# A change to a kernel

A Trainium2 kernel in raw Bass. Each change is traced through the code before it is run; then its result is given, and at the end why.

## The inputs

From the reference program:

~~~python
D_MODEL = 1024
BATCH = 1
SEQ = 1024
DEPTH = 1
D_MIX = D_MODEL
C_CONV = D_MIX // 2
V_HEAD = 64
N_HEADS = (D_MIX - C_CONV) // V_HEAD
QK_NOPE = 64
QK_ROPE = 32
QK_HEAD = QK_NOPE + QK_ROPE
Q_LORA = D_MODEL // 4
KV_LORA = D_MODEL // 8
CONV_K = 31
CONV_PAD = CONV_K // 2
D_FF = 256 * ((8 * D_MODEL // 3 + 255) // 256)
N_MOD = 9
W_IN_COLS = 2 * C_CONV + Q_LORA + KV_LORA + QK_ROPE
ROPE_THETA = 10000.0
Q_BLOCK = 128
EPS = 1e-6
kernel_name = "hybrid_conv_mla_macaron_adaln_encoder"
_drawn_inputs = setup_inputs
def setup_inputs(seed: int = 0) -> dict:
    key = jax.random.key(seed)
    ks = jax.random.split(key, 24)
    def w(k, shape, fan_in):
        return jax.random.normal(k, shape, jnp.float32) * (fan_in ** -0.5)
    def gain(k, shape):
        return 1.0 + 0.01 * jax.random.normal(k, shape, jnp.float32)
    def bias(k, shape):
        return 0.01 * jax.random.normal(k, shape, jnp.float32)
    L = DEPTH
    return {
        "x": jax.random.normal(ks[0], (BATCH, SEQ, D_MODEL), jnp.float32),
        "c": jax.random.normal(ks[1], (BATCH, D_MODEL), jnp.float32),
        "positions": jnp.broadcast_to(jnp.arange(SEQ, dtype=jnp.int32), (BATCH, SEQ)),
        "w_ada": w(ks[2], (L, D_MODEL, N_MOD * D_MODEL), D_MODEL),
        "b_ada": bias(ks[3], (L, N_MOD * D_MODEL)),
        "ffn1_wg": w(ks[4], (L, D_MODEL, D_FF), D_MODEL),
        "ffn1_wu": w(ks[5], (L, D_MODEL, D_FF), D_MODEL),
        "ffn1_wd": w(ks[6], (L, D_FF, D_MODEL), D_FF),
        "w_in": w(ks[7], (L, D_MODEL, W_IN_COLS), D_MODEL),
        "g_q_lat": gain(ks[8], (L, Q_LORA)),
        "g_kv_lat": gain(ks[9], (L, KV_LORA)),
        "w_q_up": w(ks[10], (L, Q_LORA, N_HEADS * QK_HEAD), Q_LORA),
        "w_kv_up": w(ks[11], (L, KV_LORA, N_HEADS * (QK_NOPE + V_HEAD)), KV_LORA),
        "g_q_head": gain(ks[12], (L, QK_HEAD)),
        "g_k_head": gain(ks[13], (L, QK_HEAD)),
        "conv_w": w(ks[14], (L, CONV_K, 1, C_CONV), CONV_K),
        "conv_b": bias(ks[15], (L, C_CONV)),
        "g_conv_ln": gain(ks[16], (L, C_CONV)),
        "b_conv_ln": bias(ks[17], (L, C_CONV)),
        "w_out": w(ks[18], (L, D_MIX, D_MODEL), D_MIX),
        "ffn2_wg": w(ks[19], (L, D_MODEL, D_FF), D_MODEL),
        "ffn2_wu": w(ks[20], (L, D_MODEL, D_FF), D_MODEL),
        "ffn2_wd": w(ks[21], (L, D_FF, D_MODEL), D_FF),
        "g_final": gain(ks[22], (L, D_MODEL)),
    }
def setup_inputs(seed=0):
    import zlib
    import numpy as np
    out = dict(_drawn_inputs(seed))
    spreads = {}
    factors = {'b_ada': 4.855,
     'g_q_lat': 8.0,
     'g_kv_lat': 8.0,
     'g_q_head': 8.0,
     'g_k_head': 8.0,
     'conv_b': 8.0,
     'g_conv_ln': 8.0,
     'b_conv_ln': 8.0,
     'g_final': 5.628}
    for name, (base, spread) in spreads.items():
        noise = np.random.default_rng([zlib.crc32(name.encode()), seed]).standard_normal(out[name].shape)
        drawn = base * np.exp(spread * noise) if base else spread * noise
        out[name] = __import__('jax').numpy.asarray(drawn.astype(out[name].dtype))
    for name, factor in factors.items():
        out[name] = (out[name] * factor).astype(out[name].dtype)
    return out
~~~

## The kernel

This version passes the check below. Parts that the changes do not touch are left out, as marked.

~~~python
from contextlib import ExitStack
import numpy as np
import concourse.bass as bass
from concourse import mybir
from concourse.alu_op_type import AluOpType as ALU
ACT = mybir.ActivationFunctionType
AX_X = mybir.AxisListType.X
F32 = mybir.dt.float32
F32R = mybir.dt.float32r
I32 = mybir.dt.int32
P = 128
HALF = 512
EPS = 1e-6
HI, LO = 0, 1
PASSES = ((HI, HI), (HI, LO), (LO, HI))
def build(nc, A, out):
    D = A["x"].shape[2]
    S = A["x"].shape[1]
# ... lines 19 to 21 left out
    NH = S // HALF
# ... lines 23 to 29 left out
    QK = A["g_q_head"].shape[1]
    NHD = A["w_q_up"].shape[2] // QK
# ... lines 32 to 50 left out
    with ExitStack() as ctx:
        def sem(name):
            return ctx.enter_context(nc.semaphore(name))
# ... lines 54 to 67 left out
        ident = sb("ident", [P, P])
        ones = sb("ones", [P, P])
# ... lines 70 to 72 left out
        V_LG, V_LB = V_CB + CC, V_CB + 2 * CC
# ... lines 74 to 82 left out
        negmax = sb("negmax", [P, 2, THALF])
        NZ = W_IN_L // 2
# ... lines 85 to 113 left out
        PT, R3m, XS, _xs4, ada_first, _xs5, third_c, T2, T3, wl, czh, czl, qkT, _x4, mixT = region(
# ... lines 115 to 128 left out
        BLOCK_KC = ((0, 1), (2, 3, 4), (5, 6, 7))
# ... lines 130 to 151 left out
        ps = ctx.enter_context(nc.psum_tensor("ps", [P, 8, HALF], F32))
        MISC = 7
# ... lines 154 to 249 left out
        z_turned, z_hi, z_lo = sem("z_turned"), sem("z_hi"), sem("z_lo")
        up_scaled, up_hi, up_lo, up_mm, up_out = (sem(n) for n in ("up_scaled", "up_hi", "up_lo", "up_mm", "up_out"))
        qk_sq, kn_out, qk_sum_t, qk_sum, qk_mean, qk_rstd, rope = (sem(n) for n in (
            "qk_sq", "kn_out", "qk_sum_t", "qk_sum", "qk_mean", "qk_rstd", "rope"))
        grot_in, dve_step, cs_ok, tap0, rot_step = sem("grot_in"), sem("dve_step"), sem("cs_ok"), sem("tap0"), sem("rot_step")
        conv = sem("conv")
# ... lines 256 to 262 stand in the diff
        wo_in, wo_scaled, wo_hi, wo_lo = [sem("wo_in0"), sem("wo_in1")], sem("wo_scaled"), sem("wo_hi"), sem("wo_lo")
        mix_hi, mix_lo, mix_mm, mix_added = sem("mix_hi"), sem("mix_lo"), sem("mix_mm"), sem("mix_added")
        gfin_in, o_ok = sem("gfin_in"), sem("o_ok")
        def sp_load_gu(e, f, w, g):
            if not (isinstance(g, int) and g == 0):
                e.wait_ge(*f.gu_lo(g * (2 * CPG)))
            e.dma_start(rawg[:], w[0][:, :, bass.ds(g * GW, GW)]).then_inc(f.g_in.sem, 16)
            e.dma_start(rawu[:], w[1][:, :, bass.ds(g * GW, GW)]).then_inc(f.u_in.sem, 16)
        def act_hi_gu(e, f, g, c, gate_free, ms=(0, 1)):
            for m in ms:
# ... lines 273 to 276 left out
                e.activation(W1[:, c, m, HI], raw[:, :, c * P:(c + 1) * P], ACT.Copy).then_inc(f.gu_hi.sem, 1)
        def dve_lo_gu(e, f, g, c, m):
            raw = (rawg, rawu)[m]
            e.wait_ge(*f.gu_hi(g * (2 * CPG) + (2 * c + m + 1)))
            e.tensor_tensor(W1[:, c, m, LO], raw[:, :, c * P:(c + 1) * P], W1[:, c, m, HI].bitcast(F32),
                            ALU.subtract).then_inc(f.gu_lo.sem, 1)
# ... lines 283 to 350 left out
        def dve_first_sum(e, f, n, s):
            a11, a12, a21, a22 = (quadrant(FIRST_M, c, j) for c in range(2) for j in range(2))
            a, b, op, need = ((a21, a22, ALU.add, 0), (summed(0), a11, ALU.subtract, 1), (a12, summed(1), ALU.subtract, 2),
                              (a11, a21, ALU.subtract, 0))[s]
# ... lines 355 to 360 left out
        def pool_sums(e, f, n, M):
# ... lines 362 to 365 left out
            for s, (a, b, op, need, freed) in enumerate(((a21, a22, ALU.add, 0, K_P5), (summed(0), a11, ALU.subtract, 1, K_P6),
                                                         (a12, summed(1), ALU.subtract, 2, K_P3),
# ... lines 368 to 373 left out
        def act_left_hi(e, f, M, k):
# ... lines 375 to 383 left out
            e.activation(ring[:, n % RING, HI], src, ACT.Copy).then_inc(f.w_hi.sem, 1)
        def dve_left_lo(e, f, M, k):
# ... lines 386 to 388 left out
            e.tensor_tensor(ring[:, n % RING, LO], src, ring[:, n % RING, HI].bitcast(F32), ALU.subtract).then_inc(f.w_lo.sem, 1)
# ... lines 390 to 411 left out
        def act_first(e, f, M):
# ... lines 413 to 417 left out
            e.activation(tmp[:, M % 2], ps[:, product_bank(M, K_P1)], ACT.Copy).then_inc(f.w_first.sem, 1)
# ... lines 419 to 465 left out
        def pool_hidden_sums(e, f, n, g, parts):
# ... lines 467 to 471 left out
            if 0 in parts:
# ... lines 473 to 475 left out
                e.tensor_tensor(base[:, 5], HID[:, Q11], HID[:, Q12], ALU.subtract).then_inc(f.s_sum.sem, 1)
# ... lines 477 to 480 left out
                e.tensor_tensor(base[:, 6], HID[:, Q12], HID[:, Q11], ALU.subtract).then_inc(f.s_sum.sem, 1)
            if 1 in parts:
# ... lines 483 to 486 left out
                e.tensor_tensor(base[:, 7], HID[:, Q21], base[:, 6], ALU.subtract).then_inc(f.s_sum.sem, 1)
# ... lines 488 to 558 left out
        def sp_load_right(e, f, w, to, c, half, g0, g1, part):
            rows = w[2].rearrange("p (g c) n -> p g c n", c=CPG)[:, g0:g1, c, half * HALF:(half + 1) * HALF]
            e.dma_start(to, rows).then_inc(f.r_in[part].sem, 16)
        def act_cut(e, f, n):
# ... lines 563 to 568 left out
            e.activation(pair(f, n)[:, 0, HI], left_raw(n), ACT.Copy).then_inc(f.cut_hi.sem, 1)
            wait_right(e, f, n)
            e.activation(pair(f, n)[:, 1, HI], right_raw(n), ACT.Copy).then_inc(f.cut_hi.sem, 1)
# ... lines 572 to 576 left out
        def dve_t1(e, f, g):
            e.wait_ge(*f.r_in[3 + wd_part(g)](16))
            e.tensor_tensor(wd11(g), wd12(g), wd11(g), ALU.subtract).then_inc(f.b_sum.sem, 1)
        def dve_t3(e, f, g):
            e.wait_ge(*f.r_in[3 + wd_part(g)](32))
            e.tensor_tensor(wd12(g), wd22(g), wd12(g), ALU.subtract).then_inc(f.b_sum.sem, 1)
        def dve_t2(e, f, g):
            e.wait_ge(*f.b_sum(t1_made(g)))
            e.tensor_tensor(wd11(g), wd22(g), wd11(g), ALU.subtract).then_inc(f.b_sum.sem, 1)
        def dve_t4(e, f, g):
            e.wait_ge(*f.b_sum(t2_made(g)))
            e.tensor_tensor(wd11(g), wd21(g), wd11(g), ALU.subtract).then_inc(f.b_sum.sem, 1)
# ... lines 589 to 592 left out
        def act_p1(e, f, t):
            e.wait_ge(*f.step_mm(GROUPS))
            e.activation(ub(t), bank_of(J_P1, t), ACT.Copy).then_inc(f.p_first.sem, 1)
# ... lines 596 to 727 left out
        def act_scale_row(e, n, t):
            e.wait_ge(rms_inv, n.tiles + t + 1)
            e.activation(n.rows(t), H[:, t], ACT.Copy, scale=stat[:, 2 * NT + t:2 * NT + t + 1]).then_inc(scaled, 1)
        def act_norm(e, n, shift, scale, ready, before_unit, before_rows, before_second=None):
# ... lines 732 to 754 left out
        def dve_t(e, n, p):
            b11, x12, x22, b21 = t_source(n, p)
            done = n.t_forms + 4 * p
            e.tensor_tensor(b11, x12, b11, ALU.subtract).then_inc(t_add, 1)
            e.wait_ge(t_add, done + 1)
            e.tensor_tensor(x12, x22, x12, ALU.subtract).then_inc(t_add, 1)
            e.wait_ge(t_add, done + 2)
            e.tensor_tensor(x22, x22, b11, ALU.subtract).then_inc(t_add, 1)
            e.wait_ge(t_add, done + 3)
            e.tensor_tensor(b21, b21, x22, ALU.subtract).then_inc(t_add, 1)
        def act_hi_t(e, n, p):
            for i, (to, src) in enumerate(zip(T_ORDER, t_source(n, p))):
                e.wait_ge(t_add, n.t_forms + 4 * p + i + 1)
                e.activation(to[:, HI, p], src, ACT.Copy).then_inc(t_hi, 1)
        def dve_lo_t(e, n, p):
            for i, (to, src) in enumerate(zip(T_ORDER, t_source(n, p))):
                e.wait_ge(t_hi, n.t_forms + 4 * p + i + 1)
                e.tensor_tensor(to[:, LO, p], src, to[:, HI, p].bitcast(F32), ALU.subtract).then_inc(t_lo, 1)
        BY_FORM = (2, 1, 0, 3)
        def act_hi_late(e, n, i):
            for p in (2, 3):
                e.wait_ge(t_add, n.t_forms + 4 * p + i + 1)
                e.activation(T_ORDER[i][:, HI, p], t_source(n, p)[i], ACT.Copy).then_inc(t_hi, 1)
# ... lines 778 to 807 left out
        def act_modulate(e, n, shift, scale, u):
# ... lines 809 to 812 left out
            e.activation(modulated_at(n, u), ps[:, n.banks[h][i % len(n.banks[h])]], ACT.Identity,
                         bias=modc[:, shift * KC + kc:shift * KC + kc + 1],
                         scale=modc[:, scale * KC + kc:scale * KC + kc + 1]).then_inc(modulated, 1)
        def dve_cut_x(e, n, units):
            for u in units:
# ... lines 818 to 823 left out
                e.tensor_tensor(lo, src, hi.bitcast(F32), ALU.subtract).then_inc(x_lo, 1)
# ... lines 825 to 868 left out
        def pe_block_sum(e, st):
# ... lines 870 to 873 left out
            for v in range(2):
                for j, kc in enumerate(BLOCK_KC[st]):
                    at = (v * len(BLOCK_KC[st]) + j) * P
# ... lines 877 to 894 left out
        def pe_gate1_half(e, h):
# ... lines 896 to 900 left out
            e.matmul(ps[:, MISC], ones[:], ada_acc[:, h * HALF:(h + 1) * HALF], start=True, stop=True).then_inc(acc_used, 1)
# ... lines 902 to 910 left out
        def dve_ada_column(e, v):
            e.wait_ge(acc_used, 2 * v)
            cols = slice(v * KC, (v + 1) * KC)
            e.tensor_tensor(modc[:, cols], ps[:, MISC, 0:KC], vect[:, cols], ALU.add).then_inc(mod_ok, 1)
        def dve_gate1_row(e, h):
            e.wait_ge(acc_used, 2 * G1 + h - 1)
            half = grow[:, h * HALF:(h + 1) * HALF]
            e.tensor_tensor(half, ps[:, MISC], half, ALU.add).then_inc(col_half, 1)
        def dve_row_diag(e, v, row=grow):
            e.tensor_tensor(row[:].rearrange("p (k j) -> p k j", k=KC), ident[:].unsqueeze(1).broadcast_to([P, KC, P]),
                            modc[:, v * KC:(v + 1) * KC].unsqueeze(2).broadcast_to([P, KC, P]), ALU.mult).then_inc(row_src, 1)
# ... lines 922 to 941 left out
        def sp_ffn(e, f, w, rows):
# ... lines 943 to 954 left out
            if f is fs[0]:
                e.wait_ge(*f.gu_mm(4))
                e.dma_start(grow[:], A["b_ada"][:, G1 * D:(G1 + 1) * D].broadcast_to([P, D])).then_inc(g1_in, 16)
# ... lines 958 to 1034 left out
        def act_hi_x(e, n, u):
            h, i, kc = n.place(u)
            e.wait_ge(modulated, n.units + u + 1)
            e.activation(x_form(h, kc, HI), modulated_at(n, u), ACT.Copy).then_inc(x_hi, 1)
        def dve_lo_x(e, n, u):
            h, i, kc = n.place(u)
            e.wait_ge(x_hi, n.units + u + 1)
            e.tensor_tensor(x_form(h, kc, LO), modulated_at(n, u), x_form(h, kc, HI).bitcast(F32), ALU.subtract).then_inc(x_lo, 1)
        def act_start(e, f, n):
# ... lines 1044 to 1046 left out
            def weights(c, m):
                e.wait_ge(*(f.g_in, f.u_in)[m](16))
                e.activation(W1[:, c, m, HI], (rawg, rawu)[m][:, :, c * P:(c + 1) * P], ACT.Copy).then_inc(f.gu_hi.sem, 1)
# ... lines 1050 to 1095 left out
        def dve_start(e, f, n):
            def weights(m, c):
                e.wait_ge(*f.gu_hi(CPG * m + c + 1))
                e.tensor_tensor(W1[:, c, m, LO], (rawg, rawu)[m][:, :, c * P:(c + 1) * P], W1[:, c, m, HI].bitcast(F32),
                                ALU.subtract).then_inc(f.gu_lo.sem, 1)
# ... lines 1101 to 1112 left out
            e.tensor_scalar(gains[0:QK, 0:1], gains[0:QK, 0:1], float(QK) ** -0.5, None, ALU.mult).then_inc(vec_ok, 1)
# ... lines 1114 to 1321 left out
        NU = 2 * NH
        TURNS = NHD // 2
        AUG = QK + 1
        def at(i, m):
            return (i + m // NU, m % NU)
        def pe_max(e, i, m, p, start=False):
            i, m = at(i, m)
            hp, h = divmod(m, NH)
            t = h * THALF + p
            if p == 0:
                e.wait_ge(qk_lo, i * 8 + (hp * 4 + 3 + h))
            if not start:
                e.wait_ge(s_max, i * 16 + (m * 4 + p))
            elif p >= 2:
                e.wait_ge(s_max, p - 1)
            for b in range(NH):
                mm = e.matmul(ps[:, b + (2 * (p % 2) if start else 0)], qkT[0:QK, hp, 0, HI, t * P:(t + 1) * P],
                              qkT[0:QK, hp, 1, HI, b * HALF:(b + 1) * HALF], start=True, stop=True)
            mm.then_inc(max_mm, 1)
        def dve_max(e, i, m, p, start=False):
            i, m = at(i, m)
            e.wait_ge(max_mm, i * 16 + (m * 4 + p + 1))
            b = 2 * (p % 2) if start else 0
            e.tensor_reduce(negmax[:, m % 2, p:p + 1], ps[:, b:b + NH].rearrange("p b k -> p (b k)"), AX_X, ALU.max,
                            negate=True).then_inc(s_max, 1)
        def pe_max_row(e, i, m, first=False):
# ... lines 1348 to 1376 stand in the diff
                kt = 2 * p + b
                for k, (x, y) in enumerate(PASSES):
                    mm = e.matmul(ps[:, 2 + 2 * (p % 2) + b], qkT[0:AUG, hp, 1, x, kt * P:(kt + 1) * P],
                                  qkT[0:AUG, hp, 0, y, h * HALF:(h + 1) * HALF], start=(k == 0), stop=(k == 2))
            mm.then_inc(s_mm, 1)
        def act_exp(e, i, m, p):
# ... lines 1383 to 1387 left out
        def pe_pv(e, i, m, p):
            hp = (m - 1) % NU // NH
            if p == 0:
                e.wait_ge(s_exp, i * 16 + m * 4)
                if m % NH == 1:
                    e.wait_ge(v_ok, i * 2 + (hp + 1))
                if not (isinstance(i, int) and i == 0 and m == 1):
                    e.wait_ge(pv_copied, i * 4 + (m - 1))
            for kt in (2 * p, 2 * p + 1):
                mm = e.matmul(ps[:, 6], vs[:, hp, kt], EX[(m - 1) % 2][:, kt], start=(kt == 0), stop=(kt == NT - 1))
            if p == THALF - 1:
                mm.then_inc(pv_mm, 1)
        def act_pv_copy(e, i, m):
# ... lines 1401 to 1403 left out
            e.activation(grow[:, 0:HALF], ps[:, 6], ACT.Copy).then_inc(pv_copied, 1)
# ... lines 1405 to 1409 left out
        def dve_pv_scale(e, i, m):
            hp, h = (m - 1) % NU // NH, (m - 1) % NH
            chunk = i if m >= 1 else i - 1
            e.wait_ge(pv_rec, i * 12 + 3 * m)
            dst = att[hp * VH:(hp + 1) * VH, bass.ds(chunk, 1), h * HALF:(h + 1) * HALF].rearrange("p a q -> p (a q)")
            e.tensor_tensor(dst, grow[0:VH, 0:HALF], grow[0:VH, HALF:D], ALU.mult).then_inc(pv_out, 1)
        def act_v(e, i, hp, first=False):
            hd = i * 2 + hp
            if not first:
                e.wait_ge(pv_mm, hd * 2 - 2)
            e.activation(vs[:, hp, :, 0:VH], vn[:, :, bass.ds(hd, 1), :].rearrange("p t a d -> p t (a d)"), ACT.Copy)\
                .then_inc(v_ok, 1)
        FIRST_HEAD = (0, 2, 1, 3)
        FIRST_BANKS = (3, 2, MISC, 6)
        def head_unit(n, first):
            return (FIRST_HEAD[n], FIRST_BANKS[n]) if first else (n, MISC)
        def pe_turn_head(e, i, hp, n, first=False):
            u, bank = head_unit(n, first)
            if first:
                e.wait_ge((slot_k, slot_q)[u // 2], u % 2 + 1)
            else:
# ... lines 1431 to 1437 stand in the diff
        def head_place(hp, u):
            return hp, 1 - u // 2, slice((u % 2) * HALF, (u % 2 + 1) * HALF)
        def act_head_unit(e, i, hp, n, first=False):
            u, bank = head_unit(n, first)
            hp_, m, tok = head_place(hp, u)
            e.wait_ge(qk_turned, i * 8 + (hp * 4 + n + 1))
            e.activation(qkT[0:QK, hp_, m, HI, tok], ps[0:QK, bank], ACT.Copy, scale=gains[0:QK, m:m + 1])\
                .then_inc(qk_hi, 1)
        def dve_head_unit(e, i, hp, n, first=False):
            u, bank = head_unit(n, first)
            hp_, m, tok = head_place(hp, u)
            e.wait_ge(qk_hi, i * 8 + (hp * 4 + n + 1))
            e.scalar_tensor_tensor(out=qkT[0:QK, hp_, m, LO, tok], in0=ps[0:QK, bank], scalar=gains[0:QK, m:m + 1],
                                   in1=qkT[0:QK, hp_, m, HI, tok].bitcast(F32), op0=ALU.mult, op1=ALU.subtract)\
# ... lines 1452 to 1456 left out
        def pool_inv_rms(e, t, heads=(0, NHD)):
            e.wait_ge(qk_sum, t + 1)
            e.tensor_scalar(qs[:, t], qs[:, t], 1.0 / QK, EPS, ALU.mult, ALU.add).then_inc(qk_mean, 1)
            e.wait_ge(qk_mean, t + 1)
            r, ms, power = (of_heads(x, slice(t, t + 1), *heads)
                            for x in (rqk, qs, mhalf[:].unsqueeze(1).broadcast_to([P, NT, 2 * NHD])))
            e.tensor_tensor(r, ms, power, ALU.pow).then_inc(qk_rstd, 1)
        def pool_late_inv_rms(e):
            for t in range(LATE, NT):
                r, ms, power = (of_heads(x, slice(t, t + 1), EARLY, NHD)
                                for x in (rqk, qs, mhalf[:].unsqueeze(1).broadcast_to([P, NT, 2 * NHD])))
# ... lines 1468 to 1471 left out
        def pool_slot_k(e, hd, tiles, r):
            n = tiles.stop - tiles.start
            e.tensor_tensor(slot[:, 1, tiles, 0:NOPE], kn[:, tiles, bass.ds(hd, 1), :].rearrange("p t a d -> p t (a d)"),
                            r.broadcast_to([P, n, NOPE]), ALU.mult)
            return e.tensor_tensor(slot[:, 1, tiles, NOPE:QK], kr[:, tiles], r.broadcast_to([P, n, ROPE]), ALU.mult)
        def pool_slot_q(e, hd, tiles, r):
            n = tiles.stop - tiles.start
            return e.tensor_tensor(slot[:, 0, tiles], qn[:, tiles, bass.ds(hd, 1), :].rearrange("p t a d -> p t (a d)"),
                                   r.broadcast_to([P, n, QK]), ALU.mult)
        def pool_first_slots(e):
            for h in range(NH):
# ... lines 1483 to 1490 left out
                pool_slot_q(e, 0, tiles, inv_rms(0, 0, tiles)).then_inc(slot_q, 1)
        def pool_slots(e, i, hp):
            hd = i * 2 + hp
# ... lines 1494 to 1497 left out
            pool_slot_q(e, hd, tiles, inv_rms(hd, 0, tiles)).then_inc(slot_q, 1)
        CT = TURNS - 1
        TT = (CONV_K - 1) // CT
# ... lines 1501 to 1504 left out
        def act_prod(e, i, n, first):
# ... lines 1506 to 1508 left out
            e.activation(prod[:, n % 2], ac[:, c, bass.ds(i * TT + k, S)], ACT.Copy,
                         scale=cw[:, c, bass.ds(i * TT + k, 1)]).then_inc(prod_ok, 1)
        def pool_conv(e, i, n, first):
# ... lines 1512 to 1515 left out
            first_half, second_half = slice(0, HALF), slice(HALF, S)
# ... lines 1517 to 1521 left out
        def dve_tap(e, i, chunks=(0, 1)):
            for c in chunks:
                e.wait_ge(conv, i * 2 + (c - 1))
                e.scalar_tensor_tensor(out=cv[:, c], in0=ac[:, c, bass.ds(i, S)], scalar=cw[:, c, bass.ds(i, 1)],
# ... lines 1526 to 1529 left out
        def dve_tap0(e, c, count):
            e.tensor_scalar(cv[:, c], ac[:, c, 0:S], cw[:, c, 0:1], vect[:, V_CB + c:V_CB + c + 1], ALU.mult, ALU.add)\
                .then_inc(count, 1)
        squares = (prod[:, 0], prod[:, 1], pp[:, 0], pp[:, 1])
        def pool_pair_sums(e, pairs, done):
            for n, (dst, a, b) in enumerate(pairs):
                if n == 2:
                    e.wait_ge(ln_pool, done + 2)
                e.tensor_tensor(dst, a, b, ALU.add).then_inc(ln_pool, 1)
# ... lines 1539 to 1545 stand in the diff
            e.matmul(ps[:, MISC], ones[:], pp[:, 0, h * HALF:(h + 1) * HALF], start=True, stop=True).then_inc(ln_mm, 1)
        def dve_ln_mean(e, h):
            e.wait_ge(ln_mm, h + 1)
            for c in range(CC):
                x = cv[:, c, h * HALF:(h + 1) * HALF]
                e.scalar_tensor_tensor(out=x, in0=ps[:, MISC], scalar=-1.0 / CH, in1=x, op0=ALU.mult, op1=ALU.add)\
                    .then_inc(ln_mean, 1)
        def act_ln_square(e, c):
            e.wait_ge(ln_mean, 2 * CC)
# ... lines 1555 to 1561 stand in the diff
        def dve_ln_var(e):
            e.wait_ge(ln_mm, 3)
            e.tensor_scalar(stat[:, 0:NT], ps[:, MISC, 0:NT], 1.0 / CH, 1e-5, ALU.mult, ALU.add).then_inc(ln_dve, 1)
        def dve_ln_diag(e):
            e.wait_ge(ln_pool, 7)
            e.tensor_tensor(pp[:, 1].rearrange("p (k j) -> p k j", k=NT), ident[:].unsqueeze(1).broadcast_to([P, NT, P]),
                            stat[:, NT:2 * NT].unsqueeze(2).broadcast_to([P, NT, P]), ALU.mult).then_inc(ln_dve, 1)
        def pe_ln_rstd(e):
            e.wait_ge(ln_dve, 2)
            e.wait_ge(s_max, 4 * NU * TURNS)
            for h in range(2):
                mm = e.matmul(ps[:, h], ones[:], pp[:, 1, h * HALF:(h + 1) * HALF], start=True, stop=True)
# ... lines 1574 to 1578 left out
        def act_ln_swish(e):
            for c in range(CC):
                e.wait_ge(ln_dve, 3 + c)
                e.activation(cv[:, c], cv[:, c], ACT.Silu, bias=vect[:, V_LB + c:V_LB + c + 1],
                             scale=vect[:, V_LG + c:V_LG + c + 1]).then_inc(ln_act, 1)
# ... lines 1584 to 1588 left out
        def act_wo_hi(e, c):
# ... lines 1590 to 1596 left out
            e.activation(wo[:, c, HI], wor[:, c % 2], ACT.Copy).then_inc(wo_hi, 1)
        def dve_wo_lo(e, c):
            e.wait_ge(wo_hi, c + 1)
            e.tensor_tensor(wo[:, c, LO], wor[:, c % 2], wo[:, c, HI].bitcast(F32), ALU.subtract).then_inc(wo_lo, 1)
        def run_units(e, unit):
            for m in range(NU):
                unit(0, m, True, False)
            with e.Fori(1, TURNS - 1) as i:
                for m in range(NU):
                    unit(i, m, False, False)
            for m in range(NU):
                unit(TURNS - 1, m, False, True)
        def next_head(i, m):
            return (i, 1) if m // NH == 0 else (i + 1, 0)
        def mix_src(part, t):
            return (cv, att)[part][:, :, t * P:(t + 1) * P]
# ... lines 1613 to 1615 left out
        def _(e):
# ... lines 1617 to 1667 left out
            for m, g in enumerate(("g_q_head", "g_k_head")):
                e.dma_start(grot[:, m], A[g][:, NOPE:QK].broadcast_to([P, ROPE])).then_inc(grot_in, 16)
            e.wait_ge(*U.gu_lo(2 * 2 * CPG))
            e.dma_start(wqr[:, :, 0:NHD * QK], A["w_q_up"][0].rearrange("(k p) n -> p k n", p=P)).then_inc(up_in[0], 16)
# ... lines 1672 to 1693 left out
            def final_row(n):
                if n == 6 * GROUPS:
                    e.wait_ge(*f.cut_lo(2 * 5 * GROUPS))
                    e.dma_start(gfin, A["g_final"].broadcast_to([P, D])).then_inc(gfin_in, 16)
# ... lines 1698 to 1703 left out
        def _(e):
            e.memset(gains[:], 1.0)
            e.memset(vec[:], 0.0).then_inc(consts, 1)
            e.memset(ident[:], 0.0).then_inc(consts, 1)
            e.wait_ge(consts, 2)
            e.affine_select(out=ident[:], in_=ident[:], compare_op=ALU.not_equal, fill=1.0, base=0,
                            pattern=[[-1, P]], channel_multiplier=1).then_inc(consts, 1)
            e.memset(ones[:], 1.0).then_inc(consts, 1)
# ... lines 1712 to 1721 left out
            e.memset(ac[:, :, CONV_PAD + S:ACW], 0.0)
            e.memset(cw[:, :, CONV_K:CONV_K + 2], 0.0).then_inc(pads, 1)
            e.wait_ge(z_sq, 2 * NT)
            e.tensor_scalar(zstat[:, 2 * NT:3 * NT], zstat[:, 0:NT], 1.0 / QL, EPS, ALU.mult, ALU.add)
            e.tensor_scalar(zstat[:, 3 * NT:4 * NT], zstat[:, NT:2 * NT], 1.0 / KVL, EPS, ALU.mult, ALU.add)\
                .then_inc(z_rstd, 1)
            e.wait_ge(z_rstd, 1)
# ... lines 1729 to 1734 stand in the diff
                if m % NH == 1 and not last:
                    pool_slots(e, i + 1, m // NH)
                if not last:
                    for n in products(m, 0, THALF):
                        pool_conv(e, i, n, first)
            run_units(e, unit)
# ... lines 1741 to 1758 left out
        def _(e):
# ... lines 1760 to 1821 left out
            for b in range(2):
                sigmoid(b)
                e.wait_ge(lat_in[b], 16)
                e.activation(wl[:, HI, :, b * NZ:(b + 1) * NZ], (lata, latb)[b][:], ACT.Copy).then_inc(wl_hi, 1)
# ... lines 1826 to 1832 left out
            for t in range(NT):
# ... lines 1834 to 1838 left out
                e.activation(zz[:, t], b[:, 0:QL + KVL], ACT.Copy)
                e.activation(kr[:, t], b[:, QL + KVL:W_IN_L], ACT.Copy)
# ... lines 1841 to 1847 left out
            for v in range(6):
                e.wait_ge(z_turned, v + 1)
                c, h = divmod(v, 2)
                e.activation(CZ[HI][:, c, h * HALF:(h + 1) * HALF], ps[:, 4 + v % 3], ACT.Copy).then_inc(z_hi, 1)
            sigmoid(5)
            e.wait_ge(up_scaled, QL // P)
            e.activation(wq[:, HI], wqr[:, :, 0:NHD * QK], ACT.Copy).then_inc(up_hi, 1)
            e.wait_ge(up_scaled, QL // P + 1)
            e.activation(wkv[:, HI], wkr, ACT.Copy).then_inc(up_hi, 1)
# ... lines 1857 to 1860 left out
            for t in range(NT):
                e.wait_ge(up_mm, t + 1)
                b = 4 * (t % 2)
                if t == NT - 1:
# ... lines 1865 to 1867 left out
                    e.activation(sl[:, 0:NHD * QK].rearrange("p (b n) -> p b n", b=2), ps[:, b:b + 2, 0:NHD // 2 * QK], ACT.Square,
                                 scale=zstat[:, 4 * NT + t:4 * NT + t + 1]).then_inc(qk_sq, 1)
                    e.activation(sl[:, NHD * QK:NHD * (QK + NOPE)].rearrange("p (h d) -> p h d", d=NOPE), kv[:, :, 0:NOPE], ACT.Square,
                                 scale=zstat[:, 5 * NT + t:5 * NT + t + 1]).then_inc(qk_sq, 1)
                e.activation(qn[:, t].rearrange("p (b h) d -> p b (h d)", b=2), ps[:, b:b + 2, 0:NHD // 2 * QK], ACT.Copy,
                             scale=zstat[:, 4 * NT + t:4 * NT + t + 1]).then_inc(up_out, 1)
                kv = ps[:, b + 2:b + 4].rearrange("p b (h d) -> p (b h) d", d=NOPE + VH)
                e.activation(kn[:, t], kv[:, :, 0:NOPE], ACT.Copy, scale=zstat[:, 5 * NT + t:5 * NT + t + 1]).then_inc(kn_out, 1)
                e.activation(vn[:, t], kv[:, :, NOPE:NOPE + VH], ACT.Copy, scale=zstat[:, 5 * NT + t:5 * NT + t + 1])\
                    .then_inc(up_out, 1)
                if t < NT - 1:
                    e.wait_ge(up_out, 2 * t + 1)
                    e.wait_ge(kn_out, t + 1)
                    if t >= 2:
                        e.wait_ge(qk_sum_t, t - 1)
                    sl = sq[:, t % 2]
                    e.activation(sl[:, 0:NHD * QK], qn[:, t].rearrange("p h d -> p (h d)"), ACT.Square).then_inc(qk_sq, 1)
                    e.activation(sl[:, NHD * QK:NHD * (QK + NOPE)], kn[:, t].rearrange("p h d -> p (h d)"), ACT.Square)\
# ... lines 1886 to 1895 stand in the diff
                    if p == 0 and not (first and m < 2):
                        act_pv_copy(e, *at(i, m - 1))
# ... lines 1898 to 1904 stand in the diff
                    if last and m == 2 and p < 2:
                        act_ln_square(e, 2 * p)
                        act_ln_square(e, 2 * p + 1)
                    if p == 3 and m % NH == 1 and not (last and m // NH == 1):
                        act_v(e, *next_head(i, m), first=first and m == 1)
                    act_exp(e, i, m, p)
                    if last:
                        for c in WO_HI_AT.get((m, p), ())[1:]:
                            act_wo_hi(e, c)
                    if not last:
# ... lines 1915 to 1917 left out
            act_pv_copy(e, TURNS, -1)
            act_ln_swish(e)
            act_wo_hi(e, KC - 2)
            act_pv_copy(e, TURNS, 0)
# ... lines 1922 to 1953 left out
        def _(e):
            e.wait_ge(vec_tr, 1)
            e.tensor_copy(vect[:, 0:V_CB], ps[:, MISC, 0:V_CB]).then_inc(vec_ok, 2)
# ... lines 1957 to 1997 left out
            for b in range(2):
                glu(b)
                e.wait_ge(wl_hi, b + 1)
                part = slice(b * NZ, (b + 1) * NZ)
                e.tensor_tensor(wl[:, LO, :, part], (lata, latb)[b][:], wl[:, HI, :, part].bitcast(F32), ALU.subtract)\
                    .then_inc(wl_lo, 1)
            e.wait_ge(pos_ok, 2)
            link(e.tensor_copy(posc[:], ps[:, MISC, 0:NT]))
            e.wait_ge(h_saved, 16 * NT)
            e.tensor_copy(cw[:, :, 0:CONV_K], ps[:, MISC, 64:64 + 32 * CC].rearrange("p (c k) -> p c k", k=32)[:, :, 0:CONV_K])\
                .then_inc(cw_ok, 1)
            RH = ROPE // 2
# ... lines 2010 to 2012 left out
            for h in range(2):
                part = slice(h * RH, (h + 1) * RH)
                e.tensor_scalar(trig[:, 1, :, part], trig[:, 0, :, part], 1.0 / (2 * np.pi), (0.25, 0.0)[h], ALU.mult, ALU.add)\
# ... lines 2016 to 2018 left out
            link(e.tensor_scalar(trig[:, 1], trig[:, 1], ROUND, ROUND, ALU.add, ALU.subtract))
            for part in TWO_PI:
                link(e.scalar_tensor_tensor(out=trig[:, 0], in0=trig[:, 1], scalar=-part, in1=trig[:, 0], op0=ALU.mult,
# ... lines 2022 to 2037 left out
            for v in range(6):
# ... lines 2039 to 2041 left out
                e.tensor_tensor(CZ[LO][:, c, tok], ps[:, 4 + v % 3], CZ[HI][:, c, tok].bitcast(F32), ALU.subtract)\
# ... lines 2043 to 2045 left out
            for c in range(QL // P):
                w = wqr[:, c, 0:NHD * QK]
# ... lines 2048 to 2052 left out
            e.tensor_tensor(wq[:, LO], wqr[:, :, 0:NHD * QK], wq[:, HI].bitcast(F32), ALU.subtract).then_inc(up_lo, 1)
            e.wait_ge(up_hi, 2)
            e.tensor_tensor(wkv[:, LO], wkr, wkv[:, HI].bitcast(F32), ALU.subtract).then_inc(up_lo, 1)
# ... lines 2056 to 2060 left out
            e.memset(vs[:, :, :, VH:2 * VH], 1.0).then_inc(k_ones, 1)
# ... lines 2062 to 2070 left out
            link(e.tensor_tensor(kr[:], kr[:], grot[:, 1:2].broadcast_to([P, NT, ROPE]), ALU.mult))
            cos, sin = cs[:, :, 0:RH], cs[:, :, RH:ROPE]
            part = [rt[:, 2, n].rearrange("p h d -> p (h d)")[:, 0:NT * RH].rearrange("p (t d) -> p t d", t=NT) for n in range(4)]
            x1, x2 = kr[:, :, 0:RH], kr[:, :, RH:ROPE]
            for to, a, b in ((part[0], x1, cos), (part[1], x2, sin), (part[2], x2, cos), (part[3], x1, sin)):
                link(e.tensor_tensor(to, a, b, ALU.mult))
            link(e.tensor_tensor(x1, part[0], part[1], ALU.subtract))
            e.tensor_tensor(x2, part[2], part[3], ALU.add).then_inc(rope, 1)
            def rotate_q(t, stage):
                rot = qn[:, t, :, NOPE:QK]
                pair = rot.rearrange("p h (s d) -> p h s d", s=2)
                by = [c[:, t:t + 1].unsqueeze(2).broadcast_to([P, NHD, 2, RH]) for c in (cos, sin)]
                to = [rt[:, 2 * n:2 * n + 2, t].rearrange("p s h d -> p h s d") for n in range(2)]
                if stage == 0:
                    e.tensor_tensor(rot, rot, grot[:, 0:1].broadcast_to([P, NHD, ROPE]), ALU.mult).then_inc(rot_step, 1)
# ... lines 2086 to 2089 left out
                else:
                    e.wait_ge(rot_step, 3 * t + 3)
                    e.tensor_tensor(pair[:, :, 0], to[0][:, :, 0], to[1][:, :, 1], ALU.subtract)
                    e.tensor_tensor(pair[:, :, 1], to[0][:, :, 1], to[1][:, :, 0], ALU.add).then_inc(rope, 1)
            for t in range(NT):
# ... lines 2095 to 2098 left out
                e.tensor_reduce(qs[:, t, 0:NHD], sl[:, 0:NHD * QK].rearrange("p (h d) -> p h d", d=QK), AX_X, ALU.add)
# ... lines 2100 to 2102 left out
                e.tensor_reduce(qs[:, t, NHD:2 * NHD], sl[:, NHD * QK:NHD * (QK + NOPE)].rearrange("p (h d) -> p h d", d=NOPE),
# ... lines 2104 to 2107 left out
                e.tensor_tensor(qs[:, t, NHD:2 * NHD], qs[:, t, NHD:2 * NHD], krs[:, t:t + 1].broadcast_to([P, NHD]),
                                ALU.add).then_inc(qk_sum, 1)
            rotate_q(NT - 2, 1)
            rotate_q(NT - 2, 2)
            e.wait_ge(up_out, 2 * NT - 1)
            for stage in range(3):
                rotate_q(NT - 1, stage)
            for u in range(3):
                dve_head_unit(e, 0, 0, u, True)
# ... lines 2117 to 2123 stand in the diff
                        dve_max(e, i, m + 1, p)
                    if m % NH == 0:
                        if not (last and m // NH == 1):
                            dve_head_unit(e, *next_head(i, m), p)
                    elif not last:
# ... lines 2129 to 2136 stand in the diff
                    if last and m == 3 and p == 0:
                        dve_ln_var(e)
                    if not (first and m < 2):
                        if p == 3:
                            dve_pv_scale(e, *at(i, m - 1))
                        elif not (last and m == 2 and p == 2):
                            dve_pv_recip(e, *at(i, m - 1), p)
                    if last and m == 1 and p in (1, 2):
                        dve_ln_mean(e, p - 1)
                    if last and m == 1:
                        for c in WO_LO_AT.get((m, p), ()):
                            dve_wo_lo(e, c)
                    if last and m == 3 and p == 1:
                        dve_ln_diag(e)
            run_units(e, unit)
            def cut_mix(t, part):
                if t == 0 and part == 0:
                    e.wait_ge(ln_act, 2 * CC)
                    e.wait_ge(s_mm, 4 * NU * TURNS)
                if t == 0 and part == 1:
                    e.wait_ge(pv_out, NU * TURNS)
                if t >= 2:
                    e.wait_ge(mix_mm, 2 * t - 2)
                dst = mixT[:, t % 2, HI, part * CC:(part + 1) * CC]
                e.tensor_copy(dst, mix_src(part, t)).then_inc(mix_hi, 1)
                e.wait_ge(mix_hi, 2 * t + part + 1)
                dst = mixT[:, t % 2, LO, part * CC:(part + 1) * CC]
                e.tensor_tensor(dst, mix_src(part, t), mixT[:, t % 2, HI, part * CC:(part + 1) * CC].bitcast(F32),
                                ALU.subtract).then_inc(mix_lo, 1)
            dve_ln_scale(e)
            for third in range(3):
                dve_pv_recip(e, TURNS, -1, third)
            dve_pv_scale(e, TURNS, -1)
            cut_mix(0, 0)
            dve_wo_lo(e, KC - 2)
            for third in range(3):
                dve_pv_recip(e, TURNS, 0, third)
            dve_pv_scale(e, TURNS, 0)
# ... lines 2175 to 2208 left out
        def _(e):
            e.wait_ge(consts, 5)
            e.wait_ge(vec_in, 16 * 2)
            e.transpose(ps[:, MISC, 0:V_CB], vec[0:V_CB], ident[0:V_CB, 0:V_CB]).then_inc(vec_tr, 1)
            e.wait_ge(small_in, FIRST_SMALL)
            e.transpose(ps[:, REST_BANK, 0:NV], vec[0:NV], ident[0:NV, 0:NV]).then_inc(vec_tr, 1)
# ... lines 2215 to 2230 left out
            def small_turns():
                e.wait_ge(small_in, FIRST_SMALL + 32)
                e.wait_ge(pos_ok, 1)
                for c in range(CC):
                    e.transpose(ps[:, MISC, 64 + 32 * c:64 + 32 * c + CONV_K], cwr[0:CONV_K, c * P:(c + 1) * P],
                                ident[0:CONV_K, 0:CONV_K])
                e.transpose(ps[:, MISC, 0:NT], posf[:], ident[0:NT, 0:NT]).then_inc(pos_ok, 1)
# ... lines 2238 to 2293 left out
            e.wait_ge(k_ones, 3)
# ... lines 2295 to 2314 left out
            def pe_mix(m, part):
                t, h = divmod(m, 2)
                if part == 0:
                    if m >= MB:
                        e.wait_ge(mix_added, m - MB + 1)
                    elif m == 2:
                        e.wait_ge(pv_copied, NU * TURNS)
                if h == 0:
                    e.wait_ge(mix_lo, 2 * t + 1 + part)
# ... lines 2324 to 2346 left out
def kernel(**inputs):
# ... lines 2348 to 2351 left out
    for name in _INS:
        a = np.ascontiguousarray(inputs[name])
        arrays[f"in_{name}"] = a
        A[name] = nc.dram_tensor(f"in_{name}", a.shape, mybir.dt.from_np(a.dtype), kind="ExternalInput").ap()
# ... lines 2356 to 2359 left out
~~~

## The check

Each version is built for the chip and then run in the instruction-level simulator with its race detector on. The run must end, and the outputs must be finite and agree with the reference within bounds. A version can fail by a data race, a semaphore race, a deadlock, NaN or inf, wrong values, a read of memory that it has not written, or a refusal by the build. The simulator fills memory that was never written with NaN and refuses most reads of bytes that still belong to an earlier tile.

## Change 1, to the kernel above

~~~diff
--- before.py
+++ after.py
@@ -256,7 +256,7 @@
         prod_ok, conv_add = sem("prod_ok"), sem("conv_add")
         slot_q, slot_k, k_ones = sem("slot_q"), sem("slot_k"), sem("k_ones")
         qk_turned, qk_hi, qk_lo = sem("qk_turned"), sem("qk_hi"), sem("qk_lo")
-        max_mm, s_max, m_row, m_hi, m_lo = (sem(n) for n in ("max_mm", "s_max", "m_row", "m_hi", "m_lo"))
+        max_mm, s_max, m_row, m_ok = (sem(n) for n in ("max_mm", "s_max", "m_row", "m_ok"))
         s_mm, s_exp, pv_mm, pv_rec, pv_out = (sem(n) for n in ("s_mm", "s_exp", "pv_mm", "pv_rec", "pv_out"))
         v_ok, pv_copied = sem("v_ok"), sem("pv_copied")
         ln_mean, ln_mm, ln_act, ln_pool, ln_dve = (sem(n) for n in ("ln_mean", "ln_mm", "ln_act", "ln_pool", "ln_dve"))
@@ -1348,29 +1348,23 @@
             i, m = at(i, m)
             e.wait_ge(s_max, i * 16 + (m * 4 + 4))
             if not first:
-                e.wait_ge(m_lo, i * 4 + m)
+                e.wait_ge(m_ok, i * 4 + m)
             ahead = m % NH == 1 and not (isinstance(i, int) and i == TURNS - 1 and m // NH == 1)
             e.wait_ge(qk_lo, 3 if first else i * 8 + (4 * (m // NH) + (8 if ahead else 4)))
             if isinstance(i, int) and (i, m) == (TURNS - 1, 2):
                 e.wait_ge(ln_mean, 2 * CC)
             for p in range(THALF):
-                mm = e.matmul(ps[0:1, MISC, p * P:(p + 1) * P], negmax[:, m % 2, p:p + 1], ident[:], start=True, stop=True)
+                mm = e.transpose(ps[:, MISC, p * P:(p + 1) * P], negmax[:, m % 2, p:p + 1].broadcast_to([P, P]), ident[:])
             mm.then_inc(m_row, 1)
-        def max_place(m, a):
+        def act_max(e, i, m):
+            i, m = at(i, m)
             hp, h = divmod(m, NH)
-            return qkT[QK:AUG, hp, 0, a, h * HALF:(h + 1) * HALF]
-        def act_max_hi(e, i, m):
-            i, m = at(i, m)
             e.wait_ge(m_row, i * 4 + (m + 1))
-            e.activation(max_place(m, HI), ps[0:1, MISC], ACT.Copy).then_inc(m_hi, 1)
-        def dve_max_lo(e, i, m):
-            i, m = at(i, m)
-            e.wait_ge(m_hi, i * 4 + (m + 1))
-            e.tensor_tensor(max_place(m, LO), ps[0:1, MISC], max_place(m, HI).bitcast(F32), ALU.subtract).then_inc(m_lo, 1)
+            e.activation(qkT[QK:AUG, hp, 0, HI, h * HALF:(h + 1) * HALF], ps[0:1, MISC], ACT.Copy).then_inc(m_ok, 1)
         def pe_scores(e, i, m, p):
             hp, h = divmod(m, NH)
             if p == 0:
-                e.wait_ge(m_lo, i * 4 + (m + 1))
+                e.wait_ge(m_ok, i * 4 + (m + 1))
             if not (isinstance(i, int) and i == 0 and m == 0 and p < 2):
                 e.wait_ge(s_exp, i * 16 + (m * 4 + p - 1))
             for b in range(2):
@@ -1431,7 +1425,7 @@
                 e.wait_ge((slot_k, slot_q)[u // 2], i * 2 + (hp + 2))
                 e.wait_ge(qk_lo, i * 8 + (hp * 4 + n))
                 if n == 0:
-                    e.wait_ge(m_lo, i * 4 + (hp * 2 - 1))
+                    e.wait_ge(m_ok, i * 4 + (hp * 2 - 1))
             for k in range(THALF):
                 mm = e.transpose(ps[0:QK, bank, k * P:(k + 1) * P], slot[:, 1 - u // 2, (u % 2) * THALF + k], ident[:])
             mm.then_inc(qk_turned, 1)
@@ -1539,7 +1533,7 @@
         def pe_ln_mean(e, h):
             if h == 0:
                 e.wait_ge(ln_pool, 3)
-                e.wait_ge(m_lo, NU * (TURNS - 1) + 2)
+                e.wait_ge(m_ok, NU * (TURNS - 1) + 2)
                 e.wait_ge(qk_lo, 4 * NHD)
             else:
                 e.wait_ge(ln_mean, CC)
@@ -1555,7 +1549,7 @@
             e.activation(squares[c], cv[:, c], ACT.Square).then_inc(ln_act, 1)
         def pe_ln_var(e):
             e.wait_ge(ln_pool, 6)
-            e.wait_ge(m_lo, NU * TURNS)
+            e.wait_ge(m_ok, NU * TURNS)
             for t in range(NT):
                 mm = e.matmul(ps[:, MISC, t:t + 1], pp[:, 0, t * P:(t + 1) * P], ones[:, 0:1], start=True, stop=True)
             mm.then_inc(ln_mm, 1)
@@ -1729,6 +1723,9 @@
             e.tensor_tensor(zstat[:, 4 * NT:6 * NT], zstat[:, 2 * NT:4 * NT], mhalf[:], ALU.pow).then_inc(z_rstd, 1)
             pool_first_slots(e)
             pool_slots(e, 0, 1)
+            e.wait_ge(slot_q, 3)
+            e.memset(qkT[QK:AUG, :, :, LO].bitcast(F32), 0.0).then_inc(k_ones, 1)
+            e.wait_ge(k_ones, 3)
             pool_late_inv_rms(e)
             e.wait_ge(tap0, 2)
             def unit(i, m, first, last):
@@ -1886,10 +1883,8 @@
                         .then_inc(qk_sq, 1)
             for u in range(4):
                 act_head_unit(e, 0, 0, u, True)
-            for part, scale in ((HI, 1.0), (LO, 0.0)):
-                e.activation(qkT[QK:AUG, :, 1, part], ones[QK:AUG, 0:1].unsqueeze(2).broadcast_to([1, 2, S]), ACT.Copy, scale=scale)\
-                    .then_inc(k_ones, 1)
-            act_max_hi(e, 0, 0)
+            e.activation(qkT[QK:AUG, :, 1, HI], ones[QK:AUG, 0:1].unsqueeze(2).broadcast_to([1, 2, S]), ACT.Copy).then_inc(k_ones, 1)
+            act_max(e, 0, 0)
             act_v(e, 0, 0, True)
             def unit(i, m, first, last):
                 for p in range(THALF):
@@ -1898,7 +1893,7 @@
                     if m % NH == 0 and not (last and m // NH == 1):
                         act_head_unit(e, *next_head(i, m), p)
                     if p == 3 and not (last and m == NU - 1):
-                        act_max_hi(e, i, m + 1)
+                        act_max(e, i, m + 1)
                     if last:
                         for c in WO_HI_AT.get((m, p), ())[:1]:
                             act_wo_hi(e, c)
@@ -2117,7 +2112,6 @@
             for p in range(THALF):
                 dve_max(e, 0, 0, p, True)
             dve_head_unit(e, 0, 0, 3, True)
-            dve_max_lo(e, 0, 0)
             def unit(i, m, first, last):
                 for p in range(THALF):
                     if not (last and m == NU - 1):
@@ -2129,8 +2123,6 @@
                         dve_tap(e, i * DTT + (DT + m // NH * 2 + p // 2), (p % 2,))
                     if last and m == 2 and p == 3:
                         dve_pv_recip(e, *at(i, m - 1), 2)
-                    if p == 3 and not (last and m == NU - 1):
-                        dve_max_lo(e, i, m + 1)
                     if last and m >= 2:
                         for c in WO_LO_AT.get((m, p), ()):
                             dve_wo_lo(e, c)
~~~

### Trace

1. The diff, in order.
- Semaphores: `m_hi` and `m_lo` go, `m_ok` comes.
- `pe_max_row`: waits `m_ok`. Four matmuls into `ps[0:1, MISC]` become four transposes of a broadcast `negmax` column into `ps[:, MISC]`.
- `act_max` replaces `act_max_hi` and `dve_max_lo`, and writes only HI of row 96 of `qkT`.
- `pe_scores`, `pe_turn_head`, `pe_ln_mean`, `pe_ln_var`: `m_lo` becomes `m_ok`.
- Pool: wait `slot_q` 3, memset of row 96 LO, increment `k_ones`, wait `k_ones` 3.
- ACT: one `k_ones` write instead of two; `act_max` calls.
- DVE: both `dve_max_lo` calls go.

2. Shapes. D_MIX 1024 and C_CONV 512 give NHD 8. QK is 96, AUG 97, TURNS 4, NU 4, NH 2, NT 8, and THALF 4 by its use. Row 96 is the start of a quadrant, and the memset names one partition, `[1, 2, 2, S]`, in SBUF. Pool can write that. `act_max` reads PSUM partition 0 and writes SBUF partition 96, both starts multiples of 32.

3. What does the transpose produce? The Trainium skill (TensorE, PE-mode transpose) gives out = in.T @ identity. With in[k,j] = negmax[k] for every j, out[j,k] = negmax[k]. Each of the 128 rows holds the maxima, and row 0 is the row `act_max` reads. The four outputs occupy columns 0, 128, 256 and 384 of one 2 KiB bank, all F32. Nothing accumulates between them, so bit clearing does no harm. The repeated column is only a read with step 0.

4. Values. Is a rounded maximum enough? `PASSES` multiplies K HI by Q HI, K HI by Q LO and K LO by Q HI. In row 96 that is 1 · round(-max), 1 · 0 and 0 · round(-max). Each query's scores move by one constant across all keys. The value matmul and the ones half of `vs` use the same `EX`, so the division cancels the shift. The gains are eightfold on both sides, so scores may reach several hundred; rounding in float32r then shifts them by a small amount, far from exp overflow. No wrong value arises here.

5. Does every row-96 byte have a writer before `pe_scores`? K HI is the ACT copy of `ones`. `qkT[QK:AUG, :, :, LO]` covers both heads and both of K and Q. Q HI comes from `act_max` per half, gated by `m_ok` i*4+m+1. PE has `e.wait_ge(k_ones, 3)`. The contributors are ACT 1, Pool 1 and the DVE memset of `vs` 1, for a total of 3. A wait for the full total cannot be met by a subset.

6. Can Pool's `k_ones` wait hang? ACT reaches its increment after four head units, which need `qk_turned` 4, which need `slot_k` and `slot_q` up to 2 from `pool_first_slots`, already issued. `slot_q` 3 is Pool's own third increment, in `pool_slots(e, 0, 1)`. The DVE memset precedes its rotations. PE's `k_ones` wait must lie after the four first turns, since the earlier ACT increments also came after them. The waits inside `pool_slots` are left out; a reuse of `slot` would need only `qk_turned` 4. No cycle shows.

7. Does Pool's new write meet older data sharing `qkT`'s bytes? The offsets in `region(` are left out. Pool gets there after all slots of heads 0 and 1, which need the sums of every tile and so every up-projection. Other engines were already filling `qkT` rows 0 to 95 by then. DVE's LO writes are on partitions 0 to 95, disjoint. `pe_max` reads `0:QK` only, and PE reads row 96 only after `k_ones` 3.

8. Counting `m_ok`: the first call gives 1. Units run 0 to 15, and each but the last adds one at p 3, so 16 in all. `pe_ln_var` waits 16. `pe_ln_mean` waits 4*3+2 = 14. `pe_max_row(i, m)` waits i*4+m, the preceding read; for (1,0) that is 4, for (3,3) it is 15. All are reachable, and only ACT increments it.

9. The old `m_lo` also carried DVE's progress to PE. What rode on it? At the start DVE runs four `dve_max`, then `dve_head_unit(0, 0, 3)`, formerly followed by `dve_max_lo`. So `m_lo` 1 implied `qk_lo` 4, and `m_ok` 1 does not. `pe_scores(0,0)` reads all K and Q half 0. `FIRST_HEAD = (0, 2, 1, 3)`: the fourth unit is u=3, and `head_place` makes it m = 0, tokens 512 to 1023, i.e. Q half 1. The scores do not read it. Units 0, 2 and 1 are covered by `wait_ge(qk_lo, 3 ...)` in `pe_max_row`.

10. That fourth unit also reads bank 6. Does PE overwrite it too early? `pe_scores` writes banks 2 to 5. The first `pe_pv` is for m=1, and unit 0's `pe_max(0, 1, 0)` waits `qk_lo` 0+3+1 = 4 before that. Q half 1 is protected by the same wait. Banks 2 and 3, read by the starting `dve_max` p 3, are covered by `s_max` 4.

11. Later units: head 1 of turn 0 is made in unit 0, and `pe_max_row(0,1)` has `ahead` true, waiting `qk_lo` 8. For (1,2) it waits 16; for (3,3), where `ahead` is false, 32. Those are complete heads, so new LO parts are visible. `pe_turn_head` n=0 waits `m_ok` i*4+hp*2-1: 1 for (0,1), the read of row (0,0).

12. MISC is now written on all 128 partitions. Can another reader be hit on partitions 1 to 127? Head reads are closed by `qk_lo`, row reads by `m_ok`. The layer-norm mean read is closed at (3,2) by `wait_ge(ln_mean, 2 * CC)`. The variance is written after `m_ok` 16, past the last transpose. At the start, the tile-7 ACT reads of bank 7 precede its head units, and `qk_lo` 3 follows `qk_hi` 3.

13. Removed DVE waits on `m_hi`: did DVE's later work need them? Rewriting `negmax` slot (m+1)%2 waits `max_mm`, incremented by PE after the row transpose of m-1, in PE's order. Head units wait `qk_hi`, `dve_wo_lo` waits `wo_hi`, `dve_ln_mean` waits `ln_mm`, `dve_tap` waits `conv`, `dve_pv_scale` waits `pv_rec`. The waits of `dve_pv_recip` and of `act_pv_copy` before its copy are left out.

14. `act_max` overwrites Q HI row 96 of the previous turn. It waits `m_row`, and PE issues that row after the previous turn's scores; matmuls complete in program order, says the Trainium skill on TensorE. That closes the reuse.

15. The memset writes through `bitcast(F32)` into bytes that PE reads as float32r. Zero is already a rounded value, so the number is right. Whether the builder objects to that view is not stated in the Trainium skill. It stays a small risk.

16. Weighing: no fault was followed to a failure. The riskiest access is the first `pe_scores`, whose `m_ok` wait no longer has DVE's last head unit behind it; `FIRST_HEAD` with `wait_ge(qk_lo, 3 ...)` and the `qk_lo` 4 wait in `pe_max` close it. The forecast is a pass, with leftover doubt on the F32 view of the memset and the unseen region layout.

Verdict before the run: it passes the check (chance of passing: 82 in 100).

### Result

The version passed the check. It also gave the right result on a Trainium2 chip.

## Why change 1 passed

A near version failed with a data race:

~~~text
RaceCondition: Serialization hazard (Pool instruction with Q7 core 6 writing SBUF partitions 96-111 then Pool instruction with Q7 core 0 writing SBUF partitions 96-111): the earlier instruction is Pool instruction #250 and engine Pool is only synchronized with Pool instructions through #247 when the current instruction issues; two Q7 cores both reading, or both writing, the same 16 SBUF partitions at the same time can corrupt data and hang the Pool engine (seen on trn2 hardware). Make the Pool engine wait for the earlier instruction's completion before it issues the current one.
Earlier instruction:
[cut]
~~~

From that version to this one:

~~~diff
--- before.py
+++ after.py
@@ -1724,5 +1724,7 @@
             pool_first_slots(e)
             pool_slots(e, 0, 1)
+            e.wait_ge(slot_q, 3)
             e.memset(qkT[QK:AUG, :, :, LO].bitcast(F32), 0.0).then_inc(k_ones, 1)
+            e.wait_ge(k_ones, 3)
             pool_late_inv_rms(e)
             e.wait_ge(tap0, 2)
~~~

The riskiest place is Pool's new `e.memset(qkT[QK:AUG, :, :, LO].bitcast(F32), 0.0)`. The rule that decides it comes from the message: two Q7 cores must not both read, or both write, the same 16 partitions at once. In a Pool compute instruction the cores are counted from the operand's start partition. The memset starts at partition 96, so core 0 serves 96-111. The preceding `pool_slots(e, 0, 1)` works on `slot` with all partitions from 0, so core 6 serves 96-111 there. The two touch different tensors, but the hazard concerns the partitions.

The near version had no wait between them, and its message names core 6 writing, then core 0 writing, 96-111. Pool was synchronized only through #247. #250 is likely `pool_slot_q`, the last of the three slot instructions. `e.wait_ge(slot_q, 3)` waits for it: `pool_first_slots` gives 2 over `range(NH)`, and `pool_slots` gives the third.

`e.wait_ge(k_ones, 3)` guards the other side, before `pool_late_inv_rms` uses all partitions again. Its total is ACT 1, Pool 1 and DVE 1, so it cannot be met before the memset completes. The message does not cover that side; no run of a version without only this wait is shown.

The trace in hindsight. The pass came for incomplete reasons: steps 6 and 7 looked at the Pool lines only for a hang and for meetings with other engines' data. Neither asked what orders the memset against the neighbouring Pool instructions, so the purpose of both new waits was missed, and step 16 ranked another access as riskiest.

The counts hold: `slot_q` 3, `k_ones` 3, `m_ok` 16, and `qk_lo` 3, 4, 8, 16 and 32.

Step 6 inferred where PE's `k_ones` wait stands from the earlier version's having passed, and it guessed what the waits in `pool_slots` need. Step 7 rested on the unseen `region(` layout and slot waits, step 14 on the unseen order of PE's calls. The result settles, for the build and the simulator, the doubt of step 15 about the F32 view.

To carry over. When a compute instruction on a few partitions that start above 0 is added to the Pool queue, recount the Q7 cores from its start partition and check for a completion wait both before it and after it, even where its Pool neighbours use other tensors.
